# Rebalance of the first MLP's opening, Strassen block weight order, and late modulation steps across the ACT, DVE, Pool and PE queues

A Trainium2 kernel in raw Bass, reviewed for correctness before it was run.

## The reference

~~~python
import math
import jax
import jax.numpy as jnp
from jax import lax
import numpy as np
D_MODEL = 1024
BATCH = 1
SEQ = 512
DEPTH = 2
GRID_W = 64
CTX_LEN = 256
N_EVEN = (DEPTH + 1) // 2
N_ODD = DEPTH // 2
FOURIER_GROUPS = 4
FOURIER_DIM = 128
FOURIER_WIDTH = FOURIER_GROUPS * FOURIER_DIM
NA_HEADS = 8
NA_HEAD_DIM = 64
NA_WIDTH = NA_HEADS * NA_HEAD_DIM
NA_KH_MAX = 8
NA_KW = 16
AB_IN = FOURIER_WIDTH + 3 * NA_WIDTH
AB_OUT = FOURIER_WIDTH + NA_WIDTH
DIFF_HEADS = 8
DIFF_HEAD_DIM = 64
DIFF_V_DIM = 2 * DIFF_HEAD_DIM
DIFF_QK_WIDTH = DIFF_HEADS * 2 * DIFF_HEAD_DIM
DIFF_V_WIDTH = DIFF_HEADS * DIFF_V_DIM
ROPE_THETA = 10000.0
Q_BLOCK = 128
MLP_HIDDEN = 4 * D_MODEL
NORM_EPS = 1e-6
SUBLN_EPS = 1e-5
NEG_INF = -1e30
kernel_name = 'hybrid_fourier_natten_diffattn_dit'
def rms_norm(x, g, eps=NORM_EPS):
    xf = x.astype(jnp.float32)
    y = xf * lax.rsqrt(jnp.mean(xf * xf, axis=-1, keepdims=True) + eps)
    return (y * g.astype(jnp.float32)).astype(x.dtype)
def modulate(x, g, shift, scale):
    return rms_norm(x, g) * (1.0 + scale) + shift
def squared_relu_mlp(h, w_in, w_out):
    return jnp.square(jax.nn.relu(h @ w_in)) @ w_out
def to_heads(t, n_heads):
    b, l, _ = t.shape
    return t.reshape(b, l, n_heads, -1).transpose(0, 2, 1, 3)
def dense_attention(q, k, v):
    s = jnp.einsum('bhqd,bhkd->bhqk', q, k).astype(jnp.float32) * (q.shape[-1] ** -0.5)
    p = jax.nn.softmax(s, axis=-1).astype(v.dtype)
    return jnp.einsum('bhqk,bhkd->bhqd', p, v)
def fourier_mix(f):
    b, l, _ = f.shape
    z = f.reshape(b, l, FOURIER_GROUPS, FOURIER_DIM).astype(jnp.float32)
    y = jnp.fft.fft2(z, axes=(1, 3), norm='ortho').real
    return y.reshape(b, l, FOURIER_WIDTH).astype(f.dtype)
def neighbourhood_attention(q, k, v, kc, vc, rpb):
    b, n, _ = q.shape
    h, d, w = NA_HEADS, NA_HEAD_DIM, GRID_W
    rows_n = n // w
    kh = min(NA_KH_MAX, rows_n)
    def grid(t):
        return t.reshape(b, rows_n, w, h, d).transpose(0, 3, 1, 2, 4)
    qg = grid(q) * (d ** -0.5)
    kg, vg = grid(k), grid(v)
    kch, vch = to_heads(kc, h), to_heads(vc, h)
    r = jnp.arange(rows_n)
    col = jnp.arange(w)
    row_start = jnp.clip(r - kh // 2, 0, rows_n - kh)
    key_rows = row_start[:, None] + jnp.arange(kh)
    k_win = kg[:, :, key_rows]
    v_win = vg[:, :, key_rows]
    col_start = jnp.clip(col - NA_KW // 2, 0, w - NA_KW)
    in_win = (col[None, :] >= col_start[:, None]) & (col[None, :] < col_start[:, None] + NA_KW)
    dr = key_rows - r[:, None] + (NA_KH_MAX - 1)
    dc = jnp.clip(col[None, :] - col[:, None], -(NA_KW - 1), NA_KW - 1) + (NA_KW - 1)
    bias = rpb[:, dr[:, None, :, None], dc[None, :, None, :]].astype(jnp.float32)
    s_win = jnp.einsum('bhrqd,bhrjkd->bhrqjk', qg, k_win).astype(jnp.float32) + bias
    s_win = jnp.where(in_win[:, None, :], s_win, NEG_INF)
    s_ctx = jnp.einsum('bhrqd,bhkd->bhrqk', qg, kch).astype(jnp.float32)
    s = jnp.concatenate([s_win.reshape(b, h, rows_n, w, kh * w), s_ctx], axis=-1)
    p = jax.nn.softmax(s, axis=-1).astype(v.dtype)
    p_win = p[..., :kh * w].reshape(b, h, rows_n, w, kh, w)
    p_ctx = p[..., kh * w:]
    o = (jnp.einsum('bhrqjk,bhrjkd->bhrqd', p_win, v_win)
         + jnp.einsum('bhrqk,bhkd->bhrqd', p_ctx, vch))
    return o.transpose(0, 2, 3, 1, 4).reshape(b, n, NA_WIDTH)
def fourier_na_mixer(hl, hc, w_in, w_out, rpb, with_ctx_out):
    splits = [FOURIER_WIDTH, FOURIER_WIDTH + NA_WIDTH, FOURIER_WIDTH + 2 * NA_WIDTH]
    fl, ql, kl, vl = jnp.split(hl @ w_in, splits, axis=-1)
    fc, qc, kc, vc = jnp.split(hc @ w_in, splits, axis=-1)
    yl = jnp.concatenate([fourier_mix(fl), neighbourhood_attention(ql, kl, vl, kc, vc, rpb)], axis=-1) @ w_out
    if not with_ctx_out:
        return yl, None
    oc = dense_attention(to_heads(qc, NA_HEADS), to_heads(kc, NA_HEADS), to_heads(vc, NA_HEADS))
    oc = oc.transpose(0, 2, 1, 3).reshape(hc.shape[0], hc.shape[1], NA_WIDTH)
    yc = jnp.concatenate([fourier_mix(fc), oc], axis=-1) @ w_out
    return yl, yc
def axial_rope(t, rows, cols):
    half = t.shape[-1] // 2
    nf = half // 2
    inv_freq = ROPE_THETA ** (-jnp.arange(nf, dtype=jnp.float32) / nf)
    def rotate(u, pos):
        ang = pos.astype(jnp.float32)[:, None] * inv_freq
        cos = jnp.cos(ang)[:, None, None, :]
        sin = jnp.sin(ang)[:, None, None, :]
        u = u.astype(jnp.float32)
        u1, u2 = u[..., :nf], u[..., nf:]
        return jnp.concatenate([u1 * cos - u2 * sin, u1 * sin + u2 * cos], axis=-1)
    out = jnp.concatenate([rotate(t[..., :half], rows), rotate(t[..., half:], cols)], axis=-1)
    return out.astype(t.dtype)
def diff_attn_core(q, k, v, lam):
    s = jnp.einsum('bhiqd,bhikd->bhiqk', q, k).astype(jnp.float32) * (q.shape[-1] ** -0.5)
    p = jax.nn.softmax(s, axis=-1)
    a = (p[:, :, 0] - lam * p[:, :, 1]).astype(v.dtype)
    return jnp.einsum('bhqk,bhkd->bhqd', a, v)
def diff_attention_mixer(hl, hc, w_qkv, w_out, lq1, lk1, lq2, lk2, subln_g, lam_init, rows, cols, with_ctx_out):
    h, d, dv = DIFF_HEADS, DIFF_HEAD_DIM, DIFF_V_DIM
    def project(x_):
        b_, l_, _ = x_.shape
        q, k, v = jnp.split(x_ @ w_qkv, [DIFF_QK_WIDTH, 2 * DIFF_QK_WIDTH], axis=-1)
        return q.reshape(b_, l_, h, 2, d), k.reshape(b_, l_, h, 2, d), v.reshape(b_, l_, h, dv)
    ql, kl, vl = project(hl)
    qc, kc, vc = project(hc)
    ql, kl = axial_rope(ql, rows, cols), axial_rope(kl, rows, cols)
    lam = (jnp.exp(jnp.sum((lq1 * lk1).astype(jnp.float32)))
           - jnp.exp(jnp.sum((lq2 * lk2).astype(jnp.float32))) + lam_init)
    kc_h = kc.transpose(0, 2, 3, 1, 4)
    vc_h = vc.transpose(0, 2, 1, 3)
    k_all = jnp.concatenate([kc_h, kl.transpose(0, 2, 3, 1, 4)], axis=3)
    v_all = jnp.concatenate([vc_h, vl.transpose(0, 2, 1, 3)], axis=2)
    b, n = hl.shape[0], hl.shape[1]
    nb = n // Q_BLOCK
    q_blocks = ql.reshape(b, nb, Q_BLOCK, h, 2, d).transpose(1, 0, 3, 4, 2, 5)
    ol = lax.map(lambda qb: diff_attn_core(qb, k_all, v_all, lam), q_blocks)
    ol = ol.transpose(1, 0, 3, 2, 4).reshape(b, n, h, dv)
    def head_out(o):
        o = rms_norm(o, subln_g, SUBLN_EPS) * (1.0 - lam_init)
        return o.reshape(o.shape[0], o.shape[1], DIFF_V_WIDTH) @ w_out
    yl = head_out(ol)
    if not with_ctx_out:
        return yl, None
    oc = diff_attn_core(qc.transpose(0, 2, 3, 1, 4), kc_h, vc_h, lam).transpose(0, 2, 1, 3)
    return yl, head_out(oc)
def setup_inputs(seed: int = 0) -> dict:
    key = jax.random.key(seed)
    ks = jax.random.split(key, 22)
    D = D_MODEL
    def nrm(k, shape, scale):
        return jax.random.normal(k, shape, jnp.float32) * scale
    return {
        'x': nrm(ks[0], (BATCH, SEQ, D), 1.0),
        'c': nrm(ks[1], (BATCH, D), 1.0),
        'ctx': nrm(ks[2], (BATCH, CTX_LEN, D), 1.0),
        'c_ctx': nrm(ks[3], (D,), 1.0),
        'w_mod': nrm(ks[4], (DEPTH, D, 6 * D), 0.5 * D ** -0.5),
        'b_mod': nrm(ks[5], (DEPTH, 6 * D), 0.02),
        'norm_mix_g': 1.0 + nrm(ks[6], (DEPTH, D), 0.02),
        'norm_mlp_g': 1.0 + nrm(ks[7], (DEPTH, D), 0.02),
        'w_mlp_in': nrm(ks[8], (DEPTH, D, MLP_HIDDEN), D ** -0.5),
        'w_mlp_out': nrm(ks[9], (DEPTH, MLP_HIDDEN, D), MLP_HIDDEN ** -0.5),
        'w_in_ab': nrm(ks[10], (N_EVEN, D, AB_IN), D ** -0.5),
        'w_out_ab': nrm(ks[11], (N_EVEN, AB_OUT, D), AB_OUT ** -0.5),
        'na_rpb': nrm(ks[12], (N_EVEN, NA_HEADS, 2 * NA_KH_MAX - 1, 2 * NA_KW - 1), 0.1),
        'w_qkv_diff': nrm(ks[13], (N_ODD, D, 2 * DIFF_QK_WIDTH + DIFF_V_WIDTH), D ** -0.5),
        'w_out_diff': nrm(ks[14], (N_ODD, DIFF_V_WIDTH, D), DIFF_V_WIDTH ** -0.5),
        'diff_lq1': nrm(ks[15], (N_ODD, DIFF_HEAD_DIM), 0.1),
        'diff_lk1': nrm(ks[16], (N_ODD, DIFF_HEAD_DIM), 0.1),
        'diff_lq2': nrm(ks[17], (N_ODD, DIFF_HEAD_DIM), 0.1),
        'diff_lk2': nrm(ks[18], (N_ODD, DIFF_HEAD_DIM), 0.1),
        'diff_subln_g': 1.0 + nrm(ks[19], (N_ODD, DIFF_V_DIM), 0.02),
        'final_norm_g': 1.0 + nrm(ks[20], (D,), 0.02),
    }
def reference(x, c, ctx, c_ctx, w_mod, b_mod, norm_mix_g, norm_mlp_g, w_mlp_in, w_mlp_out,
              w_in_ab, w_out_ab, na_rpb, w_qkv_diff, w_out_diff, diff_lq1, diff_lk1, diff_lq2, diff_lk2,
              diff_subln_g, final_norm_g):
    n = x.shape[1]
    t = jnp.arange(n)
    rows, cols = t // GRID_W, t % GRID_W
    c_act = jax.nn.silu(c)
    cc_act = jax.nn.silu(c_ctx)
    xl, xc = x, ctx
    for i in range(DEPTH):
        last = i == DEPTH - 1
        ml = jnp.split((c_act @ w_mod[i] + b_mod[i])[:, None, :], 6, axis=-1)
        mc = jnp.split(cc_act @ w_mod[i] + b_mod[i], 6, axis=-1)
        hl = modulate(xl, norm_mix_g[i], ml[0], ml[1])
        hc = modulate(xc, norm_mix_g[i], mc[0], mc[1])
        j = i // 2
        if i % 2 == 0:
            yl, yc = fourier_na_mixer(hl, hc, w_in_ab[j], w_out_ab[j], na_rpb[j], not last)
        else:
            lam_init = 0.8 - 0.6 * math.exp(-0.3 * i)
            yl, yc = diff_attention_mixer(hl, hc, w_qkv_diff[j], w_out_diff[j], diff_lq1[j], diff_lk1[j],
                                          diff_lq2[j], diff_lk2[j], diff_subln_g[j], lam_init,
                                          rows, cols, not last)
        xl = xl + ml[2] * yl
        xl = xl + ml[5] * squared_relu_mlp(modulate(xl, norm_mlp_g[i], ml[3], ml[4]), w_mlp_in[i], w_mlp_out[i])
        if not last:
            xc = xc + mc[2] * yc
            xc = xc + mc[5] * squared_relu_mlp(modulate(xc, norm_mlp_g[i], mc[3], mc[4]), w_mlp_in[i], w_mlp_out[i])
    return rms_norm(xl, final_norm_g)
_drawn_inputs = setup_inputs
def setup_inputs(seed=0):
    import zlib
    import numpy as np
    out = dict(_drawn_inputs(seed))
    spreads = {}
    factors = {'norm_mix_g': 8.0,
     'norm_mlp_g': 4.524,
     'na_rpb': 8.0,
     'diff_lq1': 6.785,
     'diff_lk1': 8.0,
     'diff_lq2': 7.208,
     'diff_lk2': 200.0,
     'diff_subln_g': 200.0,
     'final_norm_g': 25.963}
    for name, (base, spread) in spreads.items():
        noise = np.random.default_rng([zlib.crc32(name.encode()), seed]).standard_normal(out[name].shape)
        drawn = base * np.exp(spread * noise) if base else spread * noise
        out[name] = jnp.asarray(drawn.astype(out[name].dtype))
    for name, factor in factors.items():
        out[name] = (out[name] * factor).astype(out[name].dtype)
    return out
~~~

## The kernel before

This version passed the check below.

Parts that the change does not touch are left out, as marked.

~~~python
from contextlib import ExitStack, contextmanager
import numpy as np
import concourse.bass as bass
from concourse import mybir
F32 = mybir.dt.float32
F32R = mybir.dt.float32r
ALU = mybir.AluOpType
ACT = mybir.ActivationFunctionType
AX = mybir.AxisListType
P = 128
D = 1024
KT = D // P
LAT, CTX = 512, 256
TOK = LAT + CTX
NT = TOK // P
ROWS, COLS = 8, 64
HEADS, HD = 8, 64
HID_BLOCKS = 4
EPS, SUB_EPS = 1e-6, 1e-5
LAM_INIT = 0.8 - 0.6 * float(np.exp(-0.3))
NEG = -1e30
STAGES = [("f", 4), ("q0", 4), ("k0", 4), ("dft", 3), ("v0", 4), ("out0", 8), ("mlp0", 85),
          ("k1", 8), ("q1", 8), ("v1", 8), ("out1", 8), ("mlp1", 64)]
FIRST, UNITS = {}, 0
for _name, _n in STAGES:
    FIRST[_name] = UNITS
    UNITS += _n
SLOTS = 4
AHEAD = 3
WINDOW = [0, 64, 192, 256]
VARIANT = [0, 1, 1, 2]
PE_MODS = 12
RING = 4
BLOCKS = 8
MOD_OF = {1: [0], 2: [1], 3: [2], 4: [3], 5: [4, 5], 6: [6], 7: [7]}
MOD_LATE = {6: (10, (4, 5)), 7: (10, (6, 7)), 8: (11, (0, 1)), 9: (11, (2, 3)), 11: (11, range(4, 8))}
M0, M1 = FIRST["mlp0"], FIRST["k1"]
RAWS = 64
def block_first(b):
    return 0 if b == 0 else 8 + 11 * (b - 1) if b < 7 else 70
def block_raw(b):
    return 8 * b if b < 7 else 52
LAST_W, LAST_R = 77, 56
def _sources():
    src, freed = {}, {}
    for b in range(BLOCKS):
        w, r = block_first(b), block_raw(b)
        n = 8 if b == 0 else 0
        if b:
            src.update({w: r, w + 1: None, w + 2: r, w + 3: None, w + 4: r + 1, w + 5: r + 2, w + 6: r + 3})
            freed.update({r: w + 2, r + 1: w + 4, r + 2: w + 5, r + 3: w + 6})
            w, r, n = w + 7, r + 4, 4 if b < 6 else 0
        for i in range(n):
            src[w + i], freed[r + i] = r + i, w + i
    for i in range(8):
        src[LAST_W + i], freed[LAST_R + i] = LAST_R + i, LAST_W + i
    return src, freed
SRC, FREED = _sources()
def raw_of(u):
    return u if u < M0 else u - (M1 - M0 - RAWS) if u >= M1 else None if SRC[u - M0] is None else M0 + SRC[u - M0]
def freed_by(r):
    return r if r < M0 else r + (M1 - M0 - RAWS) if r >= M0 + RAWS else M0 + FREED[r - M0]
HPAIRS = HEADS // 2
HOLD = 12
PAD = 46
NTILES = HPAIRS * NT
class Steps:
    def __init__(self, eng, sem):
        self.eng, self.sem, self.n = eng, sem, 0
    def wait(self, ins):
        ins.then_inc(self.sem, 1)
        self.n = self.n + 1
        self.eng.wait_ge(self.sem, self.n)
    @contextmanager
    def loop(self, first, end, per):
        base = self.n - first * per
        with self.eng.Fori(first, end) as i:
# ... lines 78 to 80 left out
def build(nc, t):
    ctx = ExitStack()
    with ctx:
# ... lines 84 to 233 left out
        ps = ctx.enter_context(nc.psum_tensor("ps", [P, 8, 512], F32))
        ones = ones_r[:].bitcast(F32)
        def sem(name):
            return ctx.enter_context(nc.semaphore(name))
# ... lines 238 to 251 left out
        exp_c = sem("exp_c")
        cact_ok = sem("cact_ok")
        group_ok = sem("group_ok")
        half_summed = sem("half_summed")
        half_out = sem("half_out")
        half_turned = sem("half_turned")
        ones_ok = sem("ones_ok")
        lam_mm = sem("lam_mm")
        lam_exp = sem("lam_exp")
        lam_ok = sem("lam_ok")
        w_sums = sem("w_sums")
        tf_made = sem("tf_made")
        t_hi = sem("t_hi")
        t_lo = sem("t_lo")
        tile_done = sem("tile_done")
        relu0_made = sem("relu0_made")
        s_copied = sem("s_copied")
        s_added = sem("s_added")
        sq0_made = sem("sq0_made")
        part_relu = sem("part_relu")
        hq_hi = sem("hq_hi")
        hq_made = sem("hq_made")
        relu_made = sem("relu_made")
        relu_used = sem("relu_used")
        hid_made = sem("hid_made")
# ... lines 277 to 369 left out
        MOD_ORDER = [0, 1, 2, 3, 8, 4, 9, 5, 10, 6, 11, 7]
        def mod_vs(c):
            return 2 if c < 4 else 1
        HEAD_ORDER = [0, 2, 1, 3]
# ... lines 374 to 398 left out
        EVEN = TOK // 2
        even = ((0, 0, EVEN), (1, EVEN, EVEN))
        V_BANK = [0, 1, 2, 3, 6, 7]
# ... lines 402 to 422 left out
        NORM_TOK = [TOK, TOK, TOK, LAT, LAT]
        PAIRS = LAT // 256
        def parts(n):
            return [(xl, 0, slice(0, LAT))] + ([(xc, 1, slice(LAT, TOK))] if n == TOK else [])
        ADDED = {1: 0, 2: 56, 3: 64, 4: 96}
        SPLIT = [6, 4, 4, 4, 4]
        WHOLE = [sum(SPLIT[:i]) for i in range(5)]
        HALF = [sum(KT - s for s in SPLIT[:i]) for i in range(5)]
# ... lines 431 to 435 left out
        def width(s):
            return s.stop - s.start
        def pair_of(u, i, first):
            return u % 2 if i > 2 or not first else 2 if i == 2 else (u + 1) % 2
        def f_pair(i):
# ... lines 441 to 456 left out
        def _(sp):
# ... lines 458 to 468 left out
            def load_unit(r, first=False):
                if not first:
                    sp.wait_ge(lo_made, freed_by(r - SLOTS) + 1)
                src = t["units"][bass.ds(r, 1)].rearrange("o p n -> p (o n)")
                sp.dma_start(raw[:, r % SLOTS], src).then_inc(raw_in[r % SLOTS], 16)
            def load_unit_b(r, b):
                sp.wait_ge(lo_made, freed_by(r - SLOTS) + 1 + 16 * b)
                src = t["units"][bass.ds(r + 16 * b, 1)].rearrange("o p n -> p (o n)")
                sp.dma_start(raw[:, r % SLOTS], src).then_inc(raw_in[r % SLOTS], 16)
# ... lines 478 to 597 left out
        def _(pool):
            def low(u, pieces=1, b=None):
                pool.wait_ge(hi_made, u + 1 if b is None else u + 1 + 16 * b)
                r, s = raw_of(u), u % SLOTS
                src = w_sum if r is None else raw[:, r % SLOTS]
                for p in range(pieces):
                    sl = slice(p * (1024 // pieces), (p + 1) * (1024 // pieces))
                    ins = nc.gpsimd.tensor_tensor(w_lo[:, s, sl], src[:, sl], w_hi[:, s, sl].bitcast(F32),
                                                  op=ALU.subtract)
                ins.then_inc(lo_made, 1)
            def lows(first, last, split=0):
                for u in range(first + AHEAD, last + AHEAD):
                    low(u, 4)
# ... lines 611 to 622 left out
            def first_mlp():
                def summed(dst, a, b, op):
                    for p in range(4):
                        sl = slice(256 * p, 256 * p + 256)
# ... lines 627 to 630 left out
                for b in range(1, BLOCKS):
# ... lines 632 to 635 left out
                    def outer_sums():
# ... lines 637 to 640 left out
                        else:
                            pool.wait_ge(lo_made, M0 + block_first(b - 1) + 4)
                        summed(w_sum, a21, a22, ALU.add)
                        raw_here(0)
                        pool.wait_ge(w_sums, n + 1)
                        summed(a21, a11, a21, ALU.subtract)
                    if b < 7:
                        outer_sums()
                    low(w, 4)
                    pool.wait_ge(w_sums, n + 2)
                    pool.wait_ge(lo_made, w + 1)
                    summed(a11, w_sum, a11, ALU.subtract)
                    low(w + 1, 4)
                    raw_here(2)
                    pool.wait_ge(w_sums, n + 3)
                    pool.wait_ge(lo_made, w + 2)
                    summed(w_sum, a12, a11, ALU.subtract)
                    for j in range(2, 11 if b < 6 else 7):
                        low(w + j, 4)
                for w in range(8):
                    low(M0 + LAST_W + w, 4)
                for u in range(AHEAD):
                    low(M1 + u, 4)
            def mlp():
                u0 = FIRST["mlp1"] + AHEAD + 1
                with pool.Fori(0, HID_BLOCKS - 1) as b:
                    for i in range(16):
                        low(u0 + i, 4, b)
                for i in range(15 - AHEAD):
                    low(u0 + 48 + i, 4)
# ... lines 671 to 729 left out
            lows(FIRST["k1"] + 1, FIRST["out1"] - 1)
            pool.wait_ge(lo_made, FIRST["out1"] + AHEAD - 1)
            def keys_high1(h):
                nc.gpsimd.tensor_copy(akh[h % 2][:], k1[:, h]).then_inc(kh1, 1)
# ... lines 734 to 758 left out
            lows(FIRST["out1"] - 1, FIRST["out1"])
            pool.wait_ge(lo_made, FIRST["out1"] + AHEAD)
            for h in range(HEADS):
                if h + 1 < HEADS:
# ... lines 763 to 775 left out
            for k in range(5, KT):
                pool.wait_ge(gain_made, k - 4)
                nc.gpsimd.tensor_tensor(out_t[:, k, 256:LAT], x_gain[:, k - 5], rows_last[:], op=ALU.mult).then_inc(out_pool, 1)
        @block.scalar
        def _(act):
            def high_u(u):
                r = raw_of(u)
                act.wait_ge(raw_in[r % SLOTS], 16 * (r // SLOTS + 1))
# ... lines 784 to 788 left out
                act.wait_ge(raw_in[r % SLOTS], 64 * b + 16 * (r // SLOTS + 1))
                act.wait_ge(unit_done, u + 16 * b - (SLOTS - 1))
                nc.scalar.activation(w_hi[:, u % SLOTS], raw[:, r % SLOTS], ACT.Copy).then_inc(hi_made, 1)
            def high_sum(b, p):
                u = M0 + block_first(b) + p
                r = raw_of(u)
                act.wait_ge(w_sums, 4 * (b - 1) + {1: 1, 4: 2, 2: 3, 3: 4}[p])
                act.wait_ge(unit_done, u - (SLOTS - 1))
                nc.scalar.activation(w_hi[:, u % SLOTS], w_sum[:] if r is None else raw[:, r % SLOTS],
                                     ACT.Copy).then_inc(hi_made, 1)
            def first_mlp():
                def turn_high(j, dst, src):
                    act.wait_ge(tf_made, (2, 3, 2, 4)[j])
                    nc.scalar.activation(dst, src, ACT.Copy).then_inc(t_hi, 1)
                def first_relu(i):
                    act.wait_ge(unit_done, M0 + i + 1)
                    for bank, c0, n in both if i < 3 else even:
                        ins = nc.scalar.activation(hidl_f[:, i, c0:c0 + n], ps[:, 2 * pair_of(M0 + i, i, True) + bank, 0:n],
                                                   ACT.Relu)
                    ins.then_inc(relu0_made, 1)
                    high_u(M0 + i + 4)
                def first_high(i):
                    act.wait_ge(sq0_made, i + 1)
                    nc.scalar.activation(hidh[:, i], hidl_f[:, i], ACT.Copy).then_inc(hq_hi, 1)
                for i in range(3):
                    first_relu(i)
                for i in range(3):
                    first_high(i)
                first_relu(3)
                first_high(3)
                turn_high(0, h_hi[:, 0:4, H1], t1f[:])
                turn_high(1, t2h[:], t2f[:])
                turn_high(2, t3h[:], t3f[:])
                turn_high(3, t4h[:], t4f[:])
                def next_block(b):
                    high_u(M0 + block_first(b))
                    high_sum(b, 1)
                    high_sum(b, 2)
                next_block(1)
                for b in range(1, BLOCKS):
                    w, n = M0 + block_first(b), 4 * (b - 1)
                    def copy(side, p, q):
                        act.wait_ge(unit_done, w + p + 1)
                        nc.scalar.activation(quarter(b, q)[2], part_ps(b, side), ACT.Copy).then_inc(s_copied, 1)
                    def quarter_high(q):
                        part = quarter_ps(b, q)
                        if q < 3:
                            act.wait_ge(s_added, 3 * (b - 1) + q + 1)
                        else:
                            act.wait_ge(unit_done, w + 7)
                        nc.scalar.activation(part, part, ACT.Relu).then_inc(part_relu, 1)
                        act.wait_ge(part_relu, n + q + 1)
                        nc.scalar.activation(part, part, ACT.Square).then_inc(sq0_made, 1)
                        act.wait_ge(sq0_made, 4 * b + q + 1)
                        nc.scalar.activation(quarter(b, q)[0], part, ACT.Copy).then_inc(hq_hi, 1)
                    high_sum(b, 3)
                    copy(0, 0, 2)
                    high_sum(b, 4)
                    copy(1, 1, 1)
                    high_u(w + 5)
                    copy(0, 2, 0)
                    high_u(w + 6)
                    for q in range(4):
                        quarter_high(q)
                        if b == 6 and q in (1, 2):
                            high_sum(7, q)
                        elif b != 6 or q == 0:
                            high_u(w + 7 + q)
                    if b < 6:
# ... lines 858 to 874 left out
            def squares_part(i, m, j):
# ... lines 876 to 882 left out
                else:
                    act.wait_ge(sqp_summed[j], HALF[i] + m - SPLIT[i] - 1)
                nc.scalar.activation(tmp_b[:, m % 2, tok], x[:, m, cols], ACT.Square).then_inc(sqp_made[j], 1)
            def norm_root(i, j):
                c = slice(part(i, j)[3].start // P, part(i, j)[3].stop // P)
# ... lines 888 to 890 left out
            def h_high(i, j, k):
# ... lines 892 to 896 left out
                if j:
                    if k >= 2:
                        act.wait_ge(h_made, step(i, 1, k - 2) + 1)
                    nc.scalar.activation(tmp_b[:, k % 2, tok], tmp_a[:, k % 2, tok], ACT.Identity, bias=shift)
                nc.scalar.activation(h_hi[:, k, tok], tmp_a[:, k % 2, tok], ACT.Identity, bias=shift).then_inc(hh_made, 1)
            def tail(i, nxt):
                for m in range(4, KT):
# ... lines 904 to 936 left out
            def mlp():
                u0 = FIRST["mlp1"]
                def blk(b, first, last):
                    for i in range(12 if last else 16):
                        u = u0 + i
# ... lines 942 to 1200 left out
        def _(dve):
            st = Steps(dve, dsteps)
            V = nc.vector
# ... lines 1204 to 1241 left out
            def extract_early(m):
                dve.wait_ge(mod_rows, m - 3)
                extract(m, 6, early_acc[m % 2], 2)
            def extract_late(c, bank):
                dve.wait_ge(mod_rows, 4 + c + 1)
                extract(PE_MODS + c, bank, mod_acc, mod_vs(c))
            def extract(m, bank, buf, vs):
                idb = ident[:].unsqueeze(1).broadcast_to([P, 4, P])
                acc = buf[:].rearrange("p v (c q) -> p v c q", c=4)
                for v in range(vs):
                    ins = tt(acc[:, v], ps[:, bank + v].rearrange("p (c q) -> p c q", c=4), idb, op=ALU.mult)
                    ins.then_inc(dsteps, 1)
                    st.n = st.n + 1
                dve.wait_ge(dsteps, st.n)
                st.wait(V.tensor_reduce(modr[:, 0:vs], acc[:, 0:vs], AX.X, ALU.add))
                for v in range(vs):
                    ins = tt(mods[:, m, v], modr[:, v], b_mod[:, m], op=ALU.add)
                ins.then_inc(mod_done, 1)
            def scales(i, halves=(0, 1)):
                m = 12 * (i // 2) + 2 * (1 + 3 * (i % 2))
                vs = 2 if i < 3 else 1
                for a in halves:
                    dve.wait_ge(mod_done, (2 + 2 * a, PE_MODS, PE_MODS + 10, PE_MODS + 10)[i])
                    st.wait(V.scalar_tensor_tensor(out=gs[:, i, 0:vs, 4 * a:4 * a + 4], in0=mods[:, m + a, 0:vs, :], scalar=1.0,
                                                   in1=gains[:, i, 4 * a:4 * a + 4].unsqueeze(1).broadcast_to([P, vs, 4]),
                                                   op0=ALU.add, op1=ALU.mult))
# ... lines 1268 to 1282 left out
            def norm_root(i, j):
                c0, c1 = part(i, j)[3].start // P, part(i, j)[3].stop // P
                dve.wait_ge(norm_sqrt, 2 * i + j + 1)
                st.wait(V.reciprocal(stat[:, 48 + c0:48 + c1], stat[:, 40 + c0:40 + c1]))
                for c in range(c0, c1):
                    ins = V.tensor_scalar(diag[:, c], ident[:], stat[:, 48 + c:49 + c], None, ALU.mult)
                ins.then_inc(norm_diag, 1)
            def add_part(i, m, j):
# ... lines 1291 to 1298 left out
                V.scalar_tensor_tensor(out=x[:, m, cols], in0=ps[:, 2 * (u % 2) + j, 0:width(cols)],
                                       scalar=gate((i - 1) // 2, 2 if i % 2 else 5, v, m), in1=x[:, m, cols],
                                       op0=ALU.mult, op1=ALU.add).then_inc(x_added if j else first_added, 1)
            def t_part(i, j, k):
                x, v, cols, tok = part(i, j)
# ... lines 1304 to 1307 left out
                V.scalar_tensor_tensor(out=tmp_a[:, k % 2, tok], in0=x[:, k, cols], scalar=gs[:, i, v, k:k + 1],
                                       in1=ps[:, 6 + j, 0:width(cols)], op0=ALU.mult, op1=ALU.mult).then_inc(t_made, 1)
            def h_low(i, k):
                _, v, _, tok = part(i, 0)
# ... lines 1312 to 1314 left out
                V.scalar_tensor_tensor(out=h_lo[:, k, tok], in0=tmp_a[:, k % 2, tok], scalar=gate(i // 2, 3 * (i % 2), v, k),
                                       in1=h_hi[:, k, tok].bitcast(F32), op0=ALU.add, op1=ALU.subtract).then_inc(h_made, 1)
            def tail(i, after_first=None, after_third=None):
                add_part(i, 4, 0)
                sum_squares(i, 3)
# ... lines 1320 to 1368 left out
            def result(j, k):
                cols = part(4, j)[2]
                V.scalar_tensor_tensor(out=out_t[:, k, cols], in0=xl[:, k, cols], scalar=gains[:, 4, k:k + 1],
                                       in1=ps[:, 6 + j, 0:width(cols)], op0=ALU.mult, op1=ALU.mult).then_inc(out_made, 1)
            def last_tail():
                tail(4)
                sum_part(4, 5, 1)
                dve.wait_ge(lo_made, UNITS)
                dve.wait_ge(norm_rows, 9)
                for m in (6, 7):
# ... lines 1379 to 1404 left out
            def hidden(b, i):
# ... lines 1406 to 1410 left out
                ins.then_inc(relu_used, 1)
                dve.wait_ge(relu_used, a + 1)
                st.wait(V.tensor_copy(hid_hi[:, i, 0:n], tmp_b[:, i % 2, 0:n]))
                tt(hid_lo[:, i, 0:n], tmp_b[:, i % 2, 0:n], hid_hi[:, i, 0:n].bitcast(F32),
                   op=ALU.subtract).then_inc(hid_made, 1)
            def first_mlp():
                def turn_low(j, lo, src, hi):
                    dve.wait_ge(t_hi, j + 1)
                    tt(lo, src, hi.bitcast(F32), op=ALU.subtract).then_inc(t_lo, 1)
                def half_f(j, i, tok):
                    return (h_lo if i else h_hi)[:, 4 * j:4 * j + 4, tok].bitcast(F32)
                def differ(dst, spare, j0, tok0, j1, tok1):
                    tt(dst, half_f(j0, 0, tok0), half_f(j1, 0, tok1), op=ALU.subtract).then_inc(dsteps, 1)
                    st.n = st.n + 1
                    st.wait(tt(spare, half_f(j0, 1, tok0), half_f(j1, 1, tok1), op=ALU.subtract))
                def join(dst, other):
                    tt(dst, dst, other, op=ALU.add).then_inc(tf_made, 1)
                def less(dst, src, n, j, tok):
                    dve.wait_ge(tf_made, n)
                    st.wait(tt(dst, half_f(j, 0, tok), src, op=ALU.subtract))
                def first_square(i):
                    dve.wait_ge(relu0_made, i + 1)
                    tt(hidl_f[:, i], hidl_f[:, i], hidl_f[:, i], op=ALU.mult).then_inc(sq0_made, 1)
                def first_low(i):
                    dve.wait_ge(hq_hi, i + 1)
                    tt(hidl[:, i], hidl_f[:, i], hidh[:, i].bitcast(F32), op=ALU.subtract).then_inc(hq_made, 1)
                dve.wait_ge(h_made, step(1, 1, KT - 1) + 1)
                differ(t1f[:], t4f[:], 0, H1, 0, H0)
                join(t1f[:], t4f[:])
                first_square(0)
                first_square(1)
                first_square(2)
                for i in range(3):
                    first_low(i)
                first_square(3)
                first_low(3)
                dve.wait_ge(tf_made, 1)
                differ(t3f[:], t4f[:], 1, H1, 0, H1)
                def outer_sums(b):
                    r, n = M0 + block_raw(b), 4 * (b - 1)
                    a11, a21, _, a22 = (raw[:, (r + j) % SLOTS] for j in range(4))
                    for j in (0, 1, 3):
                        dve.wait_ge(raw_in[(r + j) % SLOTS], 16 * ((r + j) // SLOTS + 1))
                    dve.wait_ge(lo_made, M0 + block_first(b - 1) + 4)
                    tt(w_sum[:], a21, a22, op=ALU.add).then_inc(w_sums, 1)
                    dve.wait_ge(w_sums, n + 1)
                    tt(a21, a11, a21, op=ALU.subtract).then_inc(w_sums, 1)
                def add_tile(b, m):
                    w = M0 + block_first(b) + (7 if b else 4) + m // 2
                    if m % 2:
                        dve.wait_ge(unit_done, w + 1)
                    else:
                        dve.wait_ge(tile_done, 4 * b + m // 2 + 1)
                    add_pieces(0, 2 + m % 2, m, 5, xa(0, b, m))
                def steps(c, ks):
                    for k in ks:
                        mod_step(c, k)
                add_tile(0, 0)
                join(t3f[:], t4f[:])
                add_tile(0, 1)
                less(t2f[:], t1f[:], 1, 1, H1)
                join(t2f[:], half_f(1, 1, H1))
                add_tile(0, 2)
                turn_low(0, h_lo[:, 0:4, H1], t1f[:], h_hi[:, 0:4, H1])
                add_tile(0, 3)
                less(t4f[:], t2f[:], 3, 1, H0)
                add_tile(0, 4)
                turn_low(1, t2l[:], t2f[:], t2h[:])
                add_tile(0, 5)
                join(t4f[:], half_f(1, 1, H0))
                turn_low(2, t3l[:], t3f[:], t3h[:])
                add_tile(0, 6)
                add_tile(0, 7)
                turn_low(3, t4l[:], t4f[:], t4h[:])
                for b in range(1, BLOCKS):
                    c = MOD_OF[b][0]
                    def joined(side, p, q):
                        dve.wait_ge(unit_done, M0 + block_first(b) + p + 1)
                        dve.wait_ge(s_copied, 3 * (b - 1) + (3, 2, 1)[q])
                        if q < 2 and b < 7:
                            dve.wait_ge(x_added, xa(0, min(b, 6) - 1, 7) + 1)
                        elif q < 2:
                            dve.wait_ge(hq_made, 4 * b)
                        tt(quarter_ps(b, q), part_ps(b, side), quarter(b, q)[2], op=ALU.add).then_inc(s_added, 1)
                    def low(q):
                        hi, lo, _ = quarter(b, q)
                        dve.wait_ge(hq_hi, 4 * b + q + 1)
# ... lines 1498 to 1540 left out
                    if m:
                        sum_squares(2, m - 1)
                steps(9, range(6, 8))
            def mlp():
                u0 = FIRST["mlp1"]
                def blk(b, first, last):
                    for i in range(12 if last else 16):
                        u = u0 + i
                        if i < 8:
                            hidden(b, i)
                        else:
                            if first and i in (8, 12):
                                dve.wait_ge(mod_done, PE_MODS + i // 4 + 9)
                            add_x(1, u + 16 * b + 1, u % 2, i - 8, 5, xa(1, b, i - 8))
                            if last and i > 8:
                                sum_squares(4, i - 9)
                        if first:
                            if 2 <= i < 6:
                                mod_step(10, 2 * i - 4)
                                mod_step(10, 2 * i - 3)
                            elif i == 7:
                                extract_late(10, 6)
                            elif i in (8, 9):
                                for k in range(4 * i - 32, 4 * i - 28):
                                    mod_step(11, k)
                            elif i == 10:
                                extract_late(11, 6)
                blk(0, True, False)
                with st.loop(1, HID_BLOCKS - 1, 8) as b:
                    blk(b, False, False)
                blk(HID_BLOCKS - 1, False, True)
            dve.sem_inc(mod_used, RING)
            st.wait(V.memset(cact_wide[:], 0.0))
            st.wait(V.memset(mod_acc[:, 0, 0:P], 1.0))
            st.wait(V.tensor_copy(ones_r[:], mod_acc[:, 0, 0:P]))
            V.memset(eps_c[:, 0:1], EPS)
            st.wait(V.memset(eps_c[:, 1:2], SUB_EPS))
            dve.sem_inc(ones_ok, 1)
            dve.wait_ge(exp_c, 1)
            st.wait(V.tensor_scalar(ctmp[:], ctmp[:], 1.0, None, ALU.add))
            st.wait(V.reciprocal(ctmp[:], ctmp[:]))
            st.wait(tt(cact[:], cond[:], ctmp[:], op=ALU.mult))
            V.tensor_copy(cact_wide[:, :, 0:2], cact[:]).then_inc(cact_ok, 1)
            def half_add(m):
# ... lines 1585 to 1588 left out
            dve.wait_ge(x_in, 32)
            tt(ssum[:, 0:LAT], xl[:, 0], xl[:, 0], op=ALU.mult).then_inc(sq_made, 1)
            tt(ssum[:, LAT:TOK], xc[:, 0], xc[:, 0], op=ALU.mult).then_inc(sq_summed, 1)
            sum_squares(0, 1)
            sum_squares(0, 2)
            dve.wait_ge(consts_in, 16 * 6)
            lam = lam_in[:].rearrange("p (a b) -> p a b", b=2)
            tt(lam_t[0:HD, 0:2], lam[:, :, 0], lam[:, :, 1], op=ALU.mult).then_inc(lam_ok, 1)
            V.tensor_reduce(group_sum[:], ident[:].rearrange("p (g v) -> p v g", g=4)[:, 0:2], AX.X, ALU.add).then_inc(group_ok, 1)
            V.tensor_scalar(subg[:, 1:2], subg[:, 0:1], 1.0 - LAM_INIT, None, ALU.mult)
# ... lines 1599 to 1604 left out
            dve.wait_ge(lam_exp, 1)
            st.wait(V.scalar_tensor_tensor(out=lam_t[:, 4:5], in0=lam_t[:, 3:4], scalar=LAM_INIT,
                                           in1=lam_t[:, 2:3], op0=ALU.subtract, op1=ALU.subtract))
            norm_root(0, 0)
# ... lines 1609 to 1686 left out
            def out_scaled(j):
                dve.wait_ge(rows_out, j + 1)
                tt(o0_raw[j % 2][:], ps[:, 6 + j % 2, 0:256], o0_raw[j % 2][:], op=ALU.mult).then_inc(od_made, 1)
            dve.wait_ge(unit_done, FIRST["out0"])
            for n in range(2):
# ... lines 1692 to 1716 left out
            for i in range(16):
# ... lines 1718 to 1721 left out
                dve.wait_ge(unit_done, u + 1)
                st.wait(V.stream_shuffle(rt[:, 0], src, swap))
                V.scalar_tensor_tensor(out=rt[:, 1], in0=src, scalar=f, in1=cosb[:], op0=ALU.mult,
                                       op1=ALU.mult).then_inc(rope_read, 1)
                st.wait(V.scalar_tensor_tensor(out=rt[:, 2], in0=rt[:, 0], scalar=f, in1=sinb[:], op0=ALU.mult, op1=ALU.mult))
                dve.wait_ge(rope_read, i + 1)
                st.wait(tt(dst, rt[:, 1], rt[:, 2], op=ALU.add))
            dve.sem_inc(rope_done, 1)
            for n in range(1, NT, 2):
# ... lines 1731 to 1740 left out
            def ratio(n):
                dve.wait_ge(e1, 2 * n + 2)
                c, d = 22 + n % 3, 28 + 2 * (n % 3)
                st.wait(V.reciprocal(stat[:, d:d + 1], stat[:, c:c + 1]))
                st.wait(V.tensor_scalar(stat[:, d + 1:d + 2], stat[:, d:d + 1], lam_t[:, 4:5], l_first[:, n:n + 1],
                                        ALU.mult, ALU.mult))
            def combine(n):
# ... lines 1748 to 1797 left out
        def _(pe):
# ... lines 1799 to 1892 left out
            def first_three(i, u, pairs):
# ... lines 1894 to 1897 left out
                for p in range(2):
# ... lines 1899 to 1904 left out
                    for j, k in again if p else order:
                        if p == 0 and k == 0:
                            pe.wait_ge(lo_made, u + j + 1)
                        if j == 0:
                            pe.wait_ge(h_made, step(i, p, k) + 1)
# ... lines 1910 to 1918 left out
            def head_three(p, steps):
                tok = part(0, p)[3]
                for j, k in steps:
                    u = FIRST["f"] + j
                    if p == 0 and k == 0:
                        pe.wait_ge(lo_made, u + 1)
                    pe.wait_ge(h_made, step(0, p, k) + 1)
                    w = (w_hi[:, u % SLOTS, P * k:P * k + P], w_lo[:, u % SLOTS, P * k:P * k + P])
                    ins = three(ps[:, 2 * f_pair(j) + p, 0:width(tok)], w,
                                (h_hi[:, k, tok], h_lo[:, k, tok]), k == 0, k == KT - 1)
                    if p and k == KT - 1:
                        ins.then_inc(unit_done, 1)
            def values(u, j, start, stop, banks_free=None, order=range(NT), banks=V_BANK, full=None):
                s = u % SLOTS
                pe.wait_ge(lo_made, u + 1)
                for n in order:
                    if banks_free:
# ... lines 1936 to 1944 left out
            def first_mlp():
                first_three(1, M0, [pair_of(M0 + j, j, True) for j in range(3)])
                pe.wait_ge(relu0_made, 1)
                unit(M0 + 3, (M0 + 3) % SLOTS, (M0 + 3) % 2, *h_t, even)
                def second(b, before_tile):
                    for n in range(4):
                        u = M0 + block_first(b) + (7 if b else 4) + n
                        s = u % SLOTS
                        pe.wait_ge(lo_made, u + 1)
                        for m, c in ((0, 1), (1, 1), (0, 0), (1, 0)) if n == 0 else ((0, 0), (0, 1), (1, 0), (1, 1)):
                            tile = 2 * n + m
# ... lines 1956 to 1968 left out
                def before_second(b):
                    def wait(tile):
                        if b == 0 and tile == 0:
                            pe.wait_ge(relu0_made, 4)
                        elif b or tile > 1:
                            pe.wait_ge(x_added, xa(0, b, tile) - 1)
                        if tile == 5 and 0 < b < 5:
                            mod_mm(MOD_OF[b][0], 0)
                        if tile in (2, 7) and b == 5:
                            mod_mm(MOD_OF[b][tile // 7], 0)
                    return wait
                operands = (lambda k: (h_hi[:, k, H0], h_lo[:, k, H0]), lambda k: (h_hi[:, k, H1], h_lo[:, k, H1]),
                            lambda k: (t2h[:, k], t2l[:, k]), lambda k: (h_hi[:, 4 + k, H1], h_lo[:, 4 + k, H1]),
                            lambda k: (t3h[:, k], t3l[:, k]), lambda k: (h_hi[:, 4 + k, H0], h_lo[:, 4 + k, H0]),
                            lambda k: (t4h[:, k], t4l[:, k]))
                def product(b, p):
                    u = M0 + block_first(b) + p
                    s, bank = u % SLOTS, 2 * (p % 2) + (4 if b == 7 else 0)
                    pe.wait_ge(lo_made, u + 1)
                    if p in (2, 3, 4):
                        pe.wait_ge(s_copied, 3 * (b - 1) + p - 1)
# ... lines 1990 to 2019 left out
                for i in range(4):
# ... lines 2021 to 2023 left out
                    if i >= 2:
                        pe.wait_ge(x_added, ADDED[2] + i - 1)
                    unit(u, u % SLOTS, u % 2, *hid_parts, even, None if i else hid_wait)
                    if i in (0, 2):
                        mod_mm(7 + i // 2, 4)
                tail(2, u0 + 4, *hid_parts, lambda: mod_mm(9, 4))
            def mlp(layer=1):
                u0 = FIRST[f"mlp{layer}"]
                chunks = both[:1]
                def blk(b, first, last):
                    for i in range(12 if last else 16):
# ... lines 2035 to 2041 left out
                        elif i == 0:
                            pe.wait_ge(x_added, xa(layer, b, 0) - 1)
                            unit_pair(u + 16 * b, u % SLOTS, u % 2, *h_t, chunks,
                                      lambda: pe.wait_ge(x_added, xa(layer, b, 0)), None)
                        elif i == 1:
                            continue
                        elif i < 8:
                            pe.wait_ge(relu_made, ha(layer, b, i) - 1)
                        elif i < 10:
                            pe.wait_ge(relu_made, ha(layer, b, i) - 1)
                        else:
                            pe.wait_ge(x_added, xa(layer, b, i - 8) - 1)
                        if (3 if first else 2) <= i < 8:
                            unit(u + 16 * b, u % SLOTS, u % 2, *h_t, chunks)
                        elif i >= 8:
                            unit(u + 16 * b, u % SLOTS, u % 2, *hid_t, chunks,
                                 (lambda k: pe.wait_ge(hid_made, ha(layer, b, k) + 1)) if i == 8 else None)
                        if first and i in (7, 10):
                            mod_mm(10 if i == 7 else 11, 6)
                blk(0, True, False)
                with pe.Fori(1, HID_BLOCKS - 1) as b:
                    blk(b, False, False)
                blk(HID_BLOCKS - 1, False, True)
                tail(4, u0 + 16 * HID_BLOCKS - 4, *hid_t)
                last_sums()
                norm_spread(4, 1)
            def half_mm(m):
                if m == 0:
                    pe.wait_ge(cact_ok, 1)
                if m >= 3:
                    pe.wait_ge(half_out, half_index(m))
# ... lines 2073 to 2182 left out
            s = u % SLOTS
            pe.wait_ge(lo_made, u + 1)
            pe.wait_ge(u_lo_s, 4)
            for g in range(4):
# ... lines 2187 to 2192 left out
            for e in range(2):
                u = FIRST["dft"] + 1 + e
                s = u % SLOTS
                pe.wait_ge(lo_made, u + 1)
                for g in range(4):
                    if e == 0 and g % 2 == 0:
# ... lines 2199 to 2434 left out
_OUT = (P, KT, LAT)
# ... lines 2436 to 2534 left out
def kernel(**inputs):
# ... lines 2536 to 2539 left out
    t = {k: nc.dram_tensor(k + "_dram", v.shape, mybir.dt.from_np(v.dtype), kind="ExternalInput").ap()
         for k, v in data.items()}
    t["out"] = nc.dram_tensor("out_dram", _OUT, F32, kind="ExternalOutput").ap()
# ... lines 2543 to 2549 left out
~~~

## The change

The change shortens stalls in the two MLPs without altering the arithmetic. Squaring of the first hidden block moves from DVE to ACT, the token-side sums get their own `t_read` semaphore, and the turn-over of the first sum starts as soon as its last reader is done. In each Strassen block, Pool splits the third weight before it forms the block's fourth sum, ACT copies the first product before rounding weight three, and raw slot `r` is released one unit later to match. In the second MLP, modulation chunks 10 and 11 are reduced and extracted later, just before the gates that use them.

~~~diff
--- before.py
+++ after.py
@@ -32,9 +32,9 @@
 PE_MODS = 12
 RING = 4
 BLOCKS = 8
 MOD_OF = {1: [0], 2: [1], 3: [2], 4: [3], 5: [4, 5], 6: [6], 7: [7]}
-MOD_LATE = {6: (10, (4, 5)), 7: (10, (6, 7)), 8: (11, (0, 1)), 9: (11, (2, 3)), 11: (11, range(4, 8))}
+MOD_LATE = {6: (10, (4, 5)), 7: (10, (6, 7)), 8: (11, range(4)), 12: (11, range(4, 8))}
 M0, M1 = FIRST["mlp0"], FIRST["k1"]
 RAWS = 64
 def block_first(b):
     return 0 if b == 0 else 8 + 11 * (b - 1) if b < 7 else 70
@@ -47,9 +47,9 @@
         w, r = block_first(b), block_raw(b)
         n = 8 if b == 0 else 0
         if b:
             src.update({w: r, w + 1: None, w + 2: r, w + 3: None, w + 4: r + 1, w + 5: r + 2, w + 6: r + 3})
-            freed.update({r: w + 2, r + 1: w + 4, r + 2: w + 5, r + 3: w + 6})
+            freed.update({r: w + 3, r + 1: w + 4, r + 2: w + 5, r + 3: w + 6})
             w, r, n = w + 7, r + 4, 4 if b < 6 else 0
         for i in range(n):
             src[w + i], freed[r + i] = r + i, w + i
     for i in range(8):
@@ -260,8 +260,9 @@
         lam_exp = sem("lam_exp")
         lam_ok = sem("lam_ok")
         w_sums = sem("w_sums")
         tf_made = sem("tf_made")
+        t_read = sem("t_read")
         t_hi = sem("t_hi")
         t_lo = sem("t_lo")
         tile_done = sem("tile_done")
         relu0_made = sem("relu0_made")
@@ -650,13 +651,14 @@
                     pool.wait_ge(w_sums, n + 2)
                     pool.wait_ge(lo_made, w + 1)
                     summed(a11, w_sum, a11, ALU.subtract)
                     low(w + 1, 4)
+                    low(w + 2, 4)
                     raw_here(2)
                     pool.wait_ge(w_sums, n + 3)
                     pool.wait_ge(lo_made, w + 2)
                     summed(w_sum, a12, a11, ALU.subtract)
-                    for j in range(2, 11 if b < 6 else 7):
+                    for j in range(3, 11 if b < 6 else 7):
                         low(w + j, 4)
                 for w in range(8):
                     low(M0 + LAST_W + w, 4)
                 for u in range(AHEAD):
@@ -797,35 +799,43 @@
                 nc.scalar.activation(w_hi[:, u % SLOTS], w_sum[:] if r is None else raw[:, r % SLOTS],
                                      ACT.Copy).then_inc(hi_made, 1)
             def first_mlp():
                 def turn_high(j, dst, src):
-                    act.wait_ge(tf_made, (2, 3, 2, 4)[j])
+                    act.wait_ge(tf_made, (1, 3, 2, 4)[j])
+                    if j == 0:
+                        act.wait_ge(t_read, 4)
                     nc.scalar.activation(dst, src, ACT.Copy).then_inc(t_hi, 1)
                 def first_relu(i):
                     act.wait_ge(unit_done, M0 + i + 1)
                     for bank, c0, n in both if i < 3 else even:
                         ins = nc.scalar.activation(hidl_f[:, i, c0:c0 + n], ps[:, 2 * pair_of(M0 + i, i, True) + bank, 0:n],
                                                    ACT.Relu)
                     ins.then_inc(relu0_made, 1)
-                    high_u(M0 + i + 4)
+                def first_square(i):
+                    act.wait_ge(relu0_made, i + 1)
+                    nc.scalar.activation(hidl_f[:, i], hidl_f[:, i], ACT.Square).then_inc(sq0_made, 1)
                 def first_high(i):
                     act.wait_ge(sq0_made, i + 1)
                     nc.scalar.activation(hidh[:, i], hidl_f[:, i], ACT.Copy).then_inc(hq_hi, 1)
                 for i in range(3):
                     first_relu(i)
+                    high_u(M0 + i + 4)
+                    first_square(i)
                 for i in range(3):
                     first_high(i)
                 first_relu(3)
+                first_square(3)
                 first_high(3)
+                high_u(M0 + 7)
                 turn_high(0, h_hi[:, 0:4, H1], t1f[:])
                 turn_high(1, t2h[:], t2f[:])
                 turn_high(2, t3h[:], t3f[:])
-                turn_high(3, t4h[:], t4f[:])
                 def next_block(b):
                     high_u(M0 + block_first(b))
                     high_sum(b, 1)
                     high_sum(b, 2)
                 next_block(1)
+                turn_high(3, t4h[:], t4f[:])
                 for b in range(1, BLOCKS):
                     w, n = M0 + block_first(b), 4 * (b - 1)
                     def copy(side, p, q):
                         act.wait_ge(unit_done, w + p + 1)
@@ -840,10 +850,10 @@
                         act.wait_ge(part_relu, n + q + 1)
                         nc.scalar.activation(part, part, ACT.Square).then_inc(sq0_made, 1)
                         act.wait_ge(sq0_made, 4 * b + q + 1)
                         nc.scalar.activation(quarter(b, q)[0], part, ACT.Copy).then_inc(hq_hi, 1)
+                    copy(0, 0, 2)
                     high_sum(b, 3)
-                    copy(0, 0, 2)
                     high_sum(b, 4)
                     copy(1, 1, 1)
                     high_u(w + 5)
                     copy(0, 2, 0)
@@ -1419,32 +1429,25 @@
                     tt(lo, src, hi.bitcast(F32), op=ALU.subtract).then_inc(t_lo, 1)
                 def half_f(j, i, tok):
                     return (h_lo if i else h_hi)[:, 4 * j:4 * j + 4, tok].bitcast(F32)
                 def differ(dst, spare, j0, tok0, j1, tok1):
-                    tt(dst, half_f(j0, 0, tok0), half_f(j1, 0, tok1), op=ALU.subtract).then_inc(dsteps, 1)
-                    st.n = st.n + 1
-                    st.wait(tt(spare, half_f(j0, 1, tok0), half_f(j1, 1, tok1), op=ALU.subtract))
-                def join(dst, other):
+                    tt(dst, half_f(j0, 0, tok0), half_f(j1, 0, tok1), op=ALU.subtract).then_inc(t_read, 1)
+                    tt(spare, half_f(j0, 1, tok0), half_f(j1, 1, tok1), op=ALU.subtract).then_inc(t_read, 1)
+                def join(dst, other, reads=None):
+                    if reads:
+                        dve.wait_ge(t_read, reads)
                     tt(dst, dst, other, op=ALU.add).then_inc(tf_made, 1)
                 def less(dst, src, n, j, tok):
                     dve.wait_ge(tf_made, n)
                     st.wait(tt(dst, half_f(j, 0, tok), src, op=ALU.subtract))
-                def first_square(i):
-                    dve.wait_ge(relu0_made, i + 1)
-                    tt(hidl_f[:, i], hidl_f[:, i], hidl_f[:, i], op=ALU.mult).then_inc(sq0_made, 1)
                 def first_low(i):
                     dve.wait_ge(hq_hi, i + 1)
                     tt(hidl[:, i], hidl_f[:, i], hidh[:, i].bitcast(F32), op=ALU.subtract).then_inc(hq_made, 1)
                 dve.wait_ge(h_made, step(1, 1, KT - 1) + 1)
                 differ(t1f[:], t4f[:], 0, H1, 0, H0)
-                join(t1f[:], t4f[:])
-                first_square(0)
-                first_square(1)
-                first_square(2)
-                for i in range(3):
+                join(t1f[:], t4f[:], 2)
+                for i in range(4):
                     first_low(i)
-                first_square(3)
-                first_low(3)
                 dve.wait_ge(tf_made, 1)
                 differ(t3f[:], t4f[:], 1, H1, 0, H1)
                 def outer_sums(b):
                     r, n = M0 + block_raw(b), 4 * (b - 1)
@@ -1465,14 +1468,14 @@
                 def steps(c, ks):
                     for k in ks:
                         mod_step(c, k)
                 add_tile(0, 0)
-                join(t3f[:], t4f[:])
+                less(t2f[:], t1f[:], 1, 1, H1)
+                turn_low(0, h_lo[:, 0:4, H1], t1f[:], h_hi[:, 0:4, H1])
                 add_tile(0, 1)
-                less(t2f[:], t1f[:], 1, 1, H1)
+                join(t3f[:], t4f[:], 4)
+                add_tile(0, 2)
                 join(t2f[:], half_f(1, 1, H1))
-                add_tile(0, 2)
-                turn_low(0, h_lo[:, 0:4, H1], t1f[:], h_hi[:, 0:4, H1])
                 add_tile(0, 3)
                 less(t4f[:], t2f[:], 3, 1, H0)
                 add_tile(0, 4)
                 turn_low(1, t2l[:], t2f[:], t2h[:])
@@ -1480,8 +1483,9 @@
                 join(t4f[:], half_f(1, 1, H0))
                 turn_low(2, t3l[:], t3f[:], t3h[:])
                 add_tile(0, 6)
                 add_tile(0, 7)
+                dve.wait_ge(lo_made, M0 + block_first(1) + 4)
                 turn_low(3, t4l[:], t4f[:], t4h[:])
                 for b in range(1, BLOCKS):
                     c = MOD_OF[b][0]
                     def joined(side, p, q):
@@ -1549,23 +1553,19 @@
                         if i < 8:
                             hidden(b, i)
                         else:
                             if first and i in (8, 12):
+                                extract_late(i // 4 + 8, 6)
                                 dve.wait_ge(mod_done, PE_MODS + i // 4 + 9)
                             add_x(1, u + 16 * b + 1, u % 2, i - 8, 5, xa(1, b, i - 8))
                             if last and i > 8:
                                 sum_squares(4, i - 9)
                         if first:
                             if 2 <= i < 6:
                                 mod_step(10, 2 * i - 4)
                                 mod_step(10, 2 * i - 3)
-                            elif i == 7:
-                                extract_late(10, 6)
-                            elif i in (8, 9):
-                                for k in range(4 * i - 32, 4 * i - 28):
-                                    mod_step(11, k)
-                            elif i == 10:
-                                extract_late(11, 6)
+                            for k in {8: (0, 1), 9: (2, 3, 4), 10: (5, 6, 7)}.get(i, ()):
+                                mod_step(11, k)
                 blk(0, True, False)
                 with st.loop(1, HID_BLOCKS - 1, 8) as b:
                     blk(b, False, False)
                 blk(HID_BLOCKS - 1, False, True)
@@ -2055,10 +2055,10 @@
                             unit(u + 16 * b, u % SLOTS, u % 2, *h_t, chunks)
                         elif i >= 8:
                             unit(u + 16 * b, u % SLOTS, u % 2, *hid_t, chunks,
                                  (lambda k: pe.wait_ge(hid_made, ha(layer, b, k) + 1)) if i == 8 else None)
-                        if first and i in (7, 10):
-                            mod_mm(10 if i == 7 else 11, 6)
+                        if first and i in (8, 11):
+                            mod_mm(10 if i == 8 else 11, 6)
                 blk(0, True, False)
                 with pe.Fori(1, HID_BLOCKS - 1) as b:
                     blk(b, False, False)
                 blk(HID_BLOCKS - 1, False, True)
~~~

## The check

The check is the build for the chip, then a run in the instruction-level simulator with its race detector on. The run must end, and the outputs must be finite and agree with the reference within bounds. The ways it can end:

A. it passes
B. a data race: two accesses to the same memory (SBUF, PSUM or DRAM) that nothing orders, a PSUM bank conflict among them
C. a semaphore race: a wait that different increments can meet, or an increment or clear that is not ordered with a wait and can change what the wait sees
D. deadlock or hang: instructions wait on each other for ever, whether the build finds the cycle, the simulator stops, or the run times out
E. NaN or inf turns up in an output or on the way
F. wrong values: finite, but they differ from the reference by more than the check allows
G. a read of memory that was never written or still holds another tile's data, or an access out of bounds
H. the build refuses the kernel: no space, an operand or instruction that the hardware rules do not allow, or a check of the builder such as low-precision accumulation
I. the chip stops the program with an error

## The review, before the run

**Raw slot `r` in a block (highest risk).** Pool now runs `low(w + 2, 4)` before `summed(w_sum, a12, a11, ALU.subtract)`, so `a11` is still read after the old release point.
- The release moves to `r: w + 3`, so the load of `r+4` waits for `lo_made` at w+4.
- `low(w+3)` needs hi_made w+4. That comes from `high_sum(b, 3)`, which waits for the fourth `w_sums` of the block, raised by that same `summed`.
- All readers of `a11` are therefore finished. Releases stay monotone: w+3, w+4, w+5, w+6.

**Early `low(w+2)`.** It waits for hi_made w+3. `high_sum(b, 2)` gives that after `w_sums` n+3, which Pool raised just before `low(w + 1, 4)`. There is no cycle. The later loop starts at 3, so lo_made order is kept. `w_sum` is still protected by `lo_made, w + 2`.

**`copy(0, 0, 2)` before `high_sum(b, 3)`.** The copy needs unit w, which needs lo_made w+1. hi_made order is unchanged. In blocks 2 to 6 the destination's earlier readers in PE precede unit w, and the DVE reader was waited for through `s_added`.

**`tf_made` and `t_read`.**
- Joins now run t1 (1), t3 (2), t2 (3), t4 (4), matching the waits (1, 3, 2, 4).
- `t_read` gets two increments per `differ`, four in all, only from DVE and in order. The waits are 2 and 4.
- `turn_high(0)` overwrites `h_hi[:, 0:4, H1]`. DVE's last read of it is in the second `differ`, which `t_read` 4 covers. PE's last read is unit M0+3, which `first_relu(3)` covers.
- `turn_low(0)` waits for `t_hi`, so the `h_lo` half is safe too.
- The spare `t4f` is rewritten only after `tf_made` 1, and again in `less(t4f...)` after 3. The join that reads it at 2 is complete by then.

**Squares on ACT.** `first_square` waits for `relu0_made`, and `first_high` waits for `sq0_made`. The four increments remain, so `4 * b + q + 1` still fits. `first_low` follows `hq_hi`. No DVE step is needed before `first_high(3)`, so DVE doing four lows before the second `differ` cannot close a cycle with `turn_high(0)`.

**New DVE wait `lo_made, M0 + block_first(1) + 4`.** This is M0+12.
- It needs high_sum(1,3), which now follows the copy and so needs unit M0+8.
- That product uses only `h_hi`/`h_lo` at H0, not t4. ACT reaches it after `turn_high(3)`, whose `tf_made` 4 comes before this wait.
- It is safe if PE waits for `t_lo` per product, and if SP loads raws M0+8..11 before any modulation chunk that needs block 1's DVE steps. Both lines are omitted. The staggered turn order suggests both hold.

**Second MLP, modulation.**
- PE runs `mod_mm(10)` after unit 8; DVE extracts at i=8 after eight `hidden` calls, which are all that unit 8 needs.
- `mod_step(11, 0)` follows the extract that uses `mod_acc` as scratch.
- `mod_mm(11)` after unit 11 needs step (11,7), done at i=10, and tile 1's add, done at i=9. Extract 11 comes at i=12. The `mod_done` waits of 23 and 24 fit.
- Bank 6 is rewritten only after extract 10.
- Ring: (11,0..3) at load step 8 needs (10,4..7) used by i=5. (11,4..7) at step 12 needs (11,0..3) used by i=9.
- DVE needs (11,4) at i=9. If step s loads unit s+4, the load at step 12 needs only units through 8 done, so it is live. Only a lead of about eight units would lock.

**Loop counts.** `st.loop(1, HID_BLOCKS - 1, 8)` still has eight steps per trip. The steps removed from `differ` are outside it.

**Numerics.** Same formulas; `Square` is already used for the other blocks.

**Least trust.** The new DVE wait on `lo_made`, together with SP's unseen interleaving of weight and modulation loads.

A 79%, B 5%, C 2%, D 9%, E 1%, F 2%, G 1%, H 1%, I 0%.

Forecast: A.

## The result

The version passed the check. It also gave the right result on a Trainium2 chip.

## Which parts matter

Each of these was run through the same check:

- the change without its part at lines 654 to 801 (from `raw_here(2)`) of the kernel before: deadlocked ("DeadlockException: Deadlock detected! / simulate(): machine quiescent with 48 timeline(s) still parked — deadlock: /   core 0 I-10497: parked on DeviceAcquire { device: Engine { engine: PE, component: WAIT_STAGE }, role: OTHER, parts: DeviceParts { mask: 65535, mode: 0 } }")
- the change without its part at lines 809 to 822 (from `high_u(M0 + i + 4)`) of the kernel before: deadlocked ("DeadlockException: Deadlock detected! / simulate(): machine quiescent with 20 timeline(s) still parked — deadlock: /   core 0 I-10413: parked on SemWait { wait: SyncWait { sync_type: semaphore, id: 130, ant_name: Some("relu0_made"), wait_mode: sem_ge_imm, wait_value: Some(4), wait_reg: None }, receive_overhead_ns: 12 }")

## Why

The version passed, and the two runs with a part left out bear on the hand-offs between ACT and DVE in the first MLP. The remaining points come from reading the code.

**First turned sum.** DVE's order is now `add_tile(0, 0)`, `less(t2f...)`, `turn_low(0, ...)`, `add_tile(0, 1)`, `join(t3f[:], t4f[:], 4)`. `turn_low(0)` waits for `t_hi` 1, which ACT raises in `turn_high(0)`. The new tuple `(1, 3, 2, 4)` lets `turn_high(0)` go at `tf_made` 1, which comes from `join(t1f[:], t4f[:], 2)` far above.

The run without lines 654 to 801 put back the tuple `(2, 3, 2, 4)`, without the `t_read` wait, and it deadlocked. The second `tf_made` comes from the `t3f` join, which stands after `turn_low(0)` on DVE. DVE therefore waits for ACT at `turn_low(0)`, and ACT waits for a join that DVE has not reached. The printed message names only a parked PE instruction. The cycle is read from the code, and a stalled PE fits it.

**The read that the old wait covered.** `turn_high(0)` overwrites `h_hi[:, 0:4, H1]`, which the second `differ` reads. In the old kernel `tf_made` 2 came after that `differ`, so one wait covered both. At `tf_made` 1 it does not, so `act.wait_ge(t_read, 4)` is what orders the overwrite.
- Each `differ` raises `t_read` twice, so 4 means both have finished.
- `turn_low(0)` inherits the order for `h_lo` through `t_hi`.
- Changing the tuple without this wait would leave the `h_hi` overwrite unordered with that read (not run).

**Squares moved to ACT.** `first_square` waits for `relu0_made, i + 1`, and `first_high` waits for `sq0_made, i + 1`. Four increments remain, so later waits at `4 * b + q + 1` still count right.

The run without lines 809 to 822 left the squares on neither engine. ACT's `first_high(0)` then waits for `sq0_made` 1, and the only remaining increments in the printed lines are in `quarter_high`, later on the same queue. `first_relu(3)` stands after `first_high(0)`, so `relu0_made` stops at 3. The message shows a wait for 4 on `relu0_made`, which fits PE's `pe.wait_ge(relu0_made, 4)` for tile 0.

**DVE reads after writes.** `join` waits for `t_read` 2 or 4 before it uses what `differ` wrote. The second `differ` waits for `tf_made` 1 before it rewrites `t4f`. `less(t4f...)` waits for `tf_made` 3, which comes after the join that reads `t4f`.

**Raw slot `r`.** Pool now runs `low(w + 2, 4)` before `summed(w_sum, a12, a11, ALU.subtract)`, so `a11` is still read after unit w+2 is split. `freed` moves `r` to `w + 3`. `low(w + 3)` needs `high_sum(b, 3)`, which waits for the fourth `w_sums` of the block, raised by that `summed`. With the old release, the next load could overwrite `a11` during the read (not run).

**Second MLP.** `mod_mm(10)` follows unit 8 on PE. On DVE, `extract_late(10, 6)` stands after the eight `hidden` calls that feed unit 8 and before the first `add_x`. `mod_mm(11)` follows unit 11, and its extract stands at `i == 12`. The waits are for 23 and 24.

**Not settled.** The first partial run also took back Pool's reorder, so it does not test that reorder alone. The second also took back the new places of the `high_u` calls and put back the old `turn_high(3)` line, so it does not test the squares alone. No run isolates the release at `w + 3`, the wait `dve.wait_ge(lo_made, M0 + block_first(1) + 4)`, the swap of `copy(0, 0, 2)`, or `MOD_LATE`. Whether and why `turn_low(3)` needs its `lo_made` wait cannot be read from the printed lines.

## On a chip

A simulator pass leaves open whether the order also holds under the chip's own timing; the Trainium skill's page on VectorE reports that, without a semaphore, a Vector instruction can read stale data in place of what the Vector instruction before it wrote. The code puts a wait between the printed `differ`, `join` and `less` steps that depend on each other. This version gave the right result on a Trainium2 chip, which settles it for that run only.

## The review in hindsight

The forecast was right. The step that carried the riskiest overwrite was "DVE's last read of it is in the second `differ`, which `t_read` 4 covers": it found the reader that the lowered `tf_made` wait no longer covers, and the wait that replaces it. The raw-slot argument, tying `w + 3` to the fourth `w_sums`, also holds on the printed lines.

One step was right but thinner than it looked. "Joins now run t1 (1), t3 (2), t2 (3), t4 (4), matching the waits (1, 3, 2, 4)" checks the numbers but does not follow `turn_low(0)`, which now stands before the `t3f` join on DVE. That placement makes 1 necessary, and the first partial run deadlocked with 2. The review closed a possible cycle for the four `first_low` calls, but did not work out this one.

The least-trusted place, the new `lo_made` wait, was live in the passing run. No partial run tests it alone.

## What to carry to other kernels

When a wait value is lowered so that a step can start sooner, list everything the old count implied and find the wait that now covers each item. When a consumer moves earlier in one engine's queue, check that no increment its producer needs stands after it in that queue. When work moves between engines, count the semaphore's increments over both queues: here, with the squares left on neither engine, the simulator ended in a deadlock.
